# A change to a kernel

A Trainium2 kernel in Tile for eight cores. Each change is traced through the code before it is run; then its result is given, and at the end why.

## The inputs

From the reference program:

~~~python
D_MODEL = 1024
BATCH = 1
SEQ = 2048
DEPTH = 1
CTX_LEN = 256
GRID_W = 64
HG_HEADS = 8
HG_HEAD_DIM = 128
HG_WIDTH = HG_HEADS * HG_HEAD_DIM
CONV_GROUPS = 8
CONV_WIDTH = 1024
CONV_K = 3
MIX_WIDTH = HG_WIDTH + CONV_WIDTH
HG_COLS = 5 * HG_WIDTH
CONV_COLS = 4 * CONV_WIDTH
IN_COLS = HG_COLS + CONV_COLS
CHUNK = 64
EPS = 1e-6
kernel_name = 'hymba_hgrn2_shortconv_prefix_dit'
_drawn_inputs = setup_float32
def setup_float32(seed: int = 0) -> dict:
    key = jax.random.key(0)
    ks = jax.random.split(key, 13)
    f32 = jnp.float32
    x = jax.random.normal(ks[0], (BATCH, SEQ, D_MODEL), f32)
    c = jax.random.normal(ks[1], (BATCH, D_MODEL), f32)
    ctx = jax.random.normal(ks[2], (BATCH, CTX_LEN, D_MODEL), f32)
    c_ctx = jax.random.normal(ks[3], (D_MODEL,), f32)
    norm_w = 1.0 + 0.02 * jax.random.normal(ks[4], (DEPTH, D_MODEL), f32)
    w_ada = 0.5 * D_MODEL ** -0.5 * jax.random.normal(ks[5], (DEPTH, D_MODEL, 3 * D_MODEL), f32)
    b_ada = 0.02 * jax.random.normal(ks[6], (DEPTH, 3 * D_MODEL), f32)
    w_in = D_MODEL ** -0.5 * jax.random.normal(ks[7], (DEPTH, D_MODEL, IN_COLS), f32)
    hg_lb_logits = 0.1 * jax.random.normal(ks[8], (2, DEPTH + 1, HG_WIDTH), f32)
    hg_onorm_w = 1.0 + 0.02 * jax.random.normal(ks[9], (DEPTH, HG_HEAD_DIM), f32)
    conv_w = CONV_K ** -0.5 * jax.random.normal(ks[10], (DEPTH, CONV_K, CONV_WIDTH), f32)
    w_out = MIX_WIDTH ** -0.5 * jax.random.normal(ks[11], (DEPTH, MIX_WIDTH, D_MODEL), f32)
    final_norm_w = 1.0 + 0.02 * jax.random.normal(ks[12], (D_MODEL,), f32)
    return {'x': x, 'c': c, 'ctx': ctx, 'c_ctx': c_ctx, 'norm_w': norm_w, 'w_ada': w_ada,
            'b_ada': b_ada, 'w_in': w_in, 'hg_lb_logits': hg_lb_logits, 'hg_onorm_w': hg_onorm_w,
            'conv_w': conv_w, 'w_out': w_out, 'final_norm_w': final_norm_w}
def setup_float32(seed=0):
    import zlib
    import numpy as np
    out = dict(_drawn_inputs(seed))
    spreads = {}
    factors = {'ctx': 64.0,
     'c_ctx': 64.0,
     'norm_w': 6.53,
     'b_ada': 2.905,
     'hg_lb_logits': 33.684,
     'hg_onorm_w': 64.0,
     'final_norm_w': 8.357}
    for name, (base, spread) in spreads.items():
        noise = np.random.default_rng([zlib.crc32(name.encode()), seed]).standard_normal(out[name].shape)
        drawn = base * np.exp(spread * noise) if base else spread * noise
        out[name] = __import__('jax').numpy.asarray(drawn.astype(out[name].dtype))
    for name, factor in factors.items():
        out[name] = (out[name] * factor).astype(out[name].dtype)
    return out
def setup_inputs():
    return {k: jnp.asarray(v).astype(jnp.bfloat16) for k, v in setup_float32(0).items()}
~~~

## The kernel

This version passes the check below. Parts that the changes do not touch are left out, as marked.

~~~python
from concourse import mybir
import concourse.bass as bass
from concourse.masks import make_identity
from concourse.libnrt import (
    PhysicalAddress,
    get_dma_mask_from_physical,
    logical_to_physical_core_id,
)
BF = mybir.dt.bfloat16
F32 = mybir.dt.float32
I32 = mybir.dt.int32
U16 = mybir.dt.uint16
A = mybir.AluOpType
# ... lines 14 to 16 left out
GROUPS = [list(range(8))]
# ... lines 18 to 24 left out
def kernel(tc, ins, outs):
    nc = tc.nc
    out = outs[0]
    V, G, S, PE, SY = nc.vector, nc.gpsimd, nc.scalar, nc.tensor, nc.sync
    pid = SY.partition_id()
    with (
        tc.sbuf_pool(name="cst", bufs=1) as cst,
        tc.sbuf_pool(name="wk", bufs=1) as wk,
        tc.psum_pool(name="psum", bufs=2) as pp,
    ):
        def bank(tag, name, dt=F32, n=512):
            return pp.tile([128, n], dt, name=name, tag=tag)
        S.preload_act_table_set("silu_and_others")
        crow = cst.tile([16, 128], BF, name="crow")
        rows = cst.tile([19, 128], BF, name="rows")
        S.dma_start(out=crow[0:8, :], in_=ins["c"][0].rearrange("(k p) -> k p", p=128))
        SY.dma_start(out=crow[8:16, :], in_=ins["c_ctx"][:].rearrange("(k p) -> k p", p=128))
        wada = cst.tile([128, 8, 384], BF, name="wada", tag="ycv0")
        S.dma_start(out=wada[:], in_=ins["w_ada"][0].rearrange("(k p) c -> p k c", p=128))
        SY.dma_start(out=rows[16:19, :], in_=ins["b_ada"][0].rearrange("(k p) -> k p", p=128))
        G.dma_start(out=rows[0:8, :], in_=ins["norm_w"][0].rearrange("(k p) -> k p", p=128))
        G.dma_start(out=rows[8:12, :], in_=ins["hg_lb_logits"][:, :, :].rearrange("a b p -> (a b) p"))
        G.dma_start(out=rows[12:15, :], in_=ins["conv_w"][0])
        G.dma_start(out=rows[15:16, :], in_=ins["hg_onorm_w"][:, :])
        xo = [cst.tile([128, 1024], BF, name=f"xo{h}") for h in range(2)]
        xc = cst.tile([32, 1024], BF, name="xc", tag="xc")
        for h in range(2):
            for gg in range(2):
                SY.dma_start(out=xo[h][64 * gg:64 * gg + 64, :],
                             in_=ins["x"][0, bass.ds(pid * 64 + 512 * (2 * h + gg), 64), :])
        SY.dma_start(out=xc[:], in_=ins["ctx"][0, bass.ds(pid * 32, 32), :])
        W = [cst.tile([128, 8, 128], BF, name=f"W{j}", tag=f"W{j}") for j in range(9)]
        wv = ins["w_in"][0].rearrange("(k p) (j c) -> p j k c", p=128, j=9)
        wo = [None] + [cst.tile([128, 4, 1024], BF, name=f"wo{q_}") for q_ in range(1, 4)]
        wos = cst.tile([128, 3, 4, 128], BF, name="wos", tag="KT8", bufs=2)
        wos0 = cst.tile([128, 4, 128], BF, name="wos0")
        woc = ins["w_out"][0].rearrange("(q k p) c -> p q k c", p=128, k=4)
        def load_w(j, after=None):
            if after is not None:
                V.tensor_copy(out=W[j][0:1, 0, 0:1], in_=after)
            return SY.dma_start(out=W[j][:], in_=wv[:, j, :, bass.ds(pid * 128, 128)])
        load_w(2)
        ident = cst.tile([128, 128], BF, name="ident")
        make_identity(nc, ident[:])
        ones = cst.tile([128, 128], BF, name="ones")
        V.memset(ones[:], 1.0)
        mhalf = cst.tile([128, 4], F32, name="mhalf")
        V.memset(mhalf[:], -0.5)
        ip = cst.tile([128, 32], I32, name="ip")
        it = cst.tile([128, 32], I32, name="it")
        G.iota(ip[:], pattern=[[0, 32]], base=0, channel_multiplier=1)
        G.iota(it[:], pattern=[[1, 32]], base=0, channel_multiplier=0)
        V.tensor_scalar(out=ip[:], in0=ip[:], scalar1=31, scalar2=None, op0=A.bitwise_and)
        V.tensor_tensor(out=ip[:], in0=ip[:], in1=it[:], op=A.bitwise_xor)
        masks = cst.tile([128, 5, 32], U16, name="masks")
        for l in range(5):
            V.tensor_scalar(out=masks[:, l, :], in0=ip[:], scalar1=float(1 << l), scalar2=None, op0=A.is_ge)
        startup = tc.manual_schedule(engines={mybir.EngineType.PE, mybir.EngineType.Activation, mybir.EngineType.DVE})
        startup.__enter__()
        pc0 = bank("tp", "pc0", BF, 1024)
        PE.transpose(pc0[:, 0:16], crow[:, :], ident[0:16, 0:16])
        sc = cst.tile([128, 2, 8], BF, name="sc")
        S.activation(out=sc[:].rearrange("p a k -> p (a k)"), in_=pc0[:, 0:16], func=AF.Silu)
        pada = bank("tp", "pada")
        for b in range(3):
            for k in range(8):
                PE.matmul(pada[:, 2 * b:2 * b + 2], lhsT=wada[:, k, b * 128:(b + 1) * 128],
                          rhs=sc[:, :, k], start=(k == 0), stop=(k == 7))
        pcol = bank("lv", "pcol", BF, 1024)
        PE.transpose(pcol[:, 0:19], rows[:, :], ident[0:19, 0:19])
        cols = cst.tile([128, 35], F32, name="cols")
        V.tensor_copy(out=cols[:, 16:35], in_=pcol[:, 0:19])
        ada1 = cst.tile([128, 3, 2], F32, name="ada1")
        ada = cst.tile([128, 8, 6], F32, name="ada")
        V.tensor_tensor(out=ada1[:], in0=pada[:, 0:6].rearrange("p (b v) -> p b v", b=3),
                        in1=cols[:, 32:35].unsqueeze(2).broadcast_to([128, 3, 2]), op=A.add)
        load_w(3, ada1[0:1, 0, 0:1])
        hT = [cst.tile([128, 8, 512 if g < 4 else 256], BF, name=f"hT{g}", tag=f"hT{g}") for g in range(5)]
        acc = tc.collective(replica_groups=GROUPS, shared_outs=[ada[:]] + [t[:] for t in hT + wo[1:]], sems=9)
        cc = acc.__enter__()
        inc = cc.remote_dma_broadcast_einops(
            ada[:], ada1[:].rearrange("p b v -> p (b v)"), remote_sem=cc.sems[5], repeat="R p f -> S p R f")
        cc.wait_inc(cc.sems[5], inc, acquire=[ada[:]])
        ssq = cst.tile([128, 3], F32, name="ssq")
        rr = cst.tile([128, 3], F32, name="rr")
        junk = cst.tile([128, 1024], BF, name="junk")
        hs = [cst.tile([128, 8, 2, 64], BF, name=f"hs{h}", tag=f"hs{h}") for h in range(2)] + [cst.tile([128, 8, 32], BF, name="hs2")]
        def stats(h):
            n = 128 if h < 2 else 32
            x = (xo + [xc])[h]
            S.activation(out=junk[0:n, :], in_=x[:], func=AF.Square, accum_out=ssq[0:n, h:h + 1])
            sl = slice(h, h + 1)
            G.tensor_scalar(out=rr[0:n, sl], in0=ssq[0:n, sl], scalar1=1.0 / 1024, scalar2=EPS, op0=A.mult, op1=A.add)
            G.tensor_tensor(out=rr[0:n, sl], in0=rr[0:n, sl], in1=mhalf[0:n, 0:1], op=A.pow)
            dg = wk.tile([128, 128], BF, name="dg", tag="dg", bufs=2)
            V.tensor_scalar(out=dg[0:n, 0:n], in0=ident[0:n, 0:n], scalar1=rr[0:n, sl], scalar2=None, op0=A.mult)
            pts = []
            for b in range(2):
                pt = bank("pj" if h == 0 else "cj" if h == 1 else "tp", f"pt{h}b{b}")
                for k in range(4):
                    PE.matmul(pt[:, k * n:(k + 1) * n], lhsT=x[:, (4 * b + k) * 128:(4 * b + k + 1) * 128],
                              rhs=dg[0:n, 0:n], start=True, stop=True)
                pts.append(pt)
            return pts
        def evac(h, pts):
            n, v = (128, 0) if h < 2 else (32, 1)
            for k in range(8):
                i = pts[k // 4][:, (k % 4) * n:(k % 4 + 1) * n]
                if h < 2:
                    i = i.rearrange("p (g t) -> p g t", g=2)
                    o = hs[h][:, k]
                else:
                    o = hs[h][:, k, :]
                if k < 4:
                    V.tensor_scalar(out=o, in0=i, scalar1=gs[:, v, k:k + 1],
                                    scalar2=sh[:, v, k:k + 1], op0=A.mult, op1=A.add)
                else:
                    S.activation(out=o, in_=i, func=AF.Identity, scale=gs[:, v, k:k + 1], bias=sh[:, v, k:k + 1])
        def share(g):
            src = hs[g // 2][:, :, g % 2, :] if g < 4 else hs[2][:]
# ... lines 145 to 156 stand in the diff
            n = NCH[h]
            T.append([cst.tile([128, 2, 128 >> l, n], F32, name=f"T{h}{l}", tag=f"T{n}_{l}", bufs=2 if l == 7 else 1) for l in range(8)])
            th.append([T[h][0][:, d] for d in range(2)])
            T16.append([cst.tile([128, 2, 128 >> l, n], BF, name=f"Tb{h}{l}", tag=f"Tb{n}_{l}") for l in range(7)])
            K.append(cst.tile([128, 2, 128, n], BF, name=f"K{h}"))
            VT.append(cst.tile([128, n, 128], BF, name=f"VT{h}"))
            if h < 2:
                Q.append(cst.tile([128, 2, 128, n], BF, name=f"Q{h}"))
# ... lines 165 to 201 stand in the diff
            t = T16[h][l][:].rearrange("p d (b e) c -> p d b e c", e=2)
            dT, dA = d
            nb = 64 >> l
            a = x[:, dA, :, e]
            return V.tensor_tensor(out=a, in0=a,
                            in1=t[:, dT, :, 1 - e, :].unsqueeze(2).broadcast_to([128, nb, c, n]), op=A.mult)
        def update(h, l):
            scale_blocks(h, l, K[h], (0, 0), 0)
            scale_blocks(h, l, K[h], (1, 1), 1)
            if h < 2:
                scale_blocks(h, l, Q[h], (0, 1), 1)
                return scale_blocks(h, l, Q[h], (1, 0), 0)
        def interleaved(arr, l, j, ch):
            c = 1 << l
            full = arr[:]
            pstride = full.ap[0][0]
            off = full.offset + (32 * j) * 8 + ch
            return bass.AP(full.tensor, off, [[pstride, 128], [2 * c * 8, 16 // c], [128 * 8 + c * 8, 2], [8, c]])
        def merged(arr, l):
            c = 1 << l
            full = arr[:]
            x = cst.tile([128, 128, 8], BF, name="X", tag=f"hs{l % 2}")
            S.activation(
                out=x[:].rearrange("p (b e i) c -> p b e (i c)", e=2, i=c), func=AF.Copy,
                in_=bass.AP(full.tensor, full.offset,
# ... lines 227 to 233 stand in the diff
            kd = cst.tile([128, 128, 8], BF, name="kd", tag="xc")
            V.tensor_tensor(out=kd[:], in0=K[h][:, 0], in1=K[h][:, 1], op=A.add)
            ps = bank("lv", f"lvd{h}")
            for ch in range(8):
                for j in range(4):
# ... lines 239 to 250 stand in the diff
                                  rhs=interleaved(Q[h], l, j, ch), start=True, stop=True, tile_position=(0, 32 * j))
# ... lines 252 to 260 stand in the diff
                    b = slice(32 * j, 32 * j + 32)
                    o = slice(32 * (j ^ 1), 32 * (j ^ 1) + 32)
                    PE.matmul(ps[b, 32 * ch:32 * ch + 32], lhsT=K[h][:, j & 1, b, ch], rhs=Q[h][:, (j & 1) ^ 1, o, ch],
                              start=True, stop=True, tile_position=(0, 32 * j))
            for j in range(4):
                b = slice(32 * j, 32 * j + 32)
# ... lines 267 to 272 stand in the diff
                    b = slice(32 * j, 32 * j + 32)
                    e = j // 2
                    o = slice(64 * (1 - e), 64 * (1 - e) + 64)
                    PE.matmul(ps[b, 64 * ch:64 * ch + 64], lhsT=K[h][:, e, b, ch], rhs=Q[h][:, 1 - e, o, ch],
                              start=True, stop=True, tile_position=(0, 32 * j))
            for e in range(2):
# ... lines 279 to 285 stand in the diff
            for d in range(2):
                ps = bank("tp", f"kt{h}{d}", BF, 1024)
                for ch in range(n):
                    PE.transpose(ps[:, ch * 128:(ch + 1) * 128], K[h][:, d, :, ch], ident[:])
                S.activation(out=KT[h][:, d].rearrange("p c k -> p (c k)"), in_=ps[:, 0:128 * n], func=AF.Copy)
        St = [[cst.tile([128, 8, 128], BF, name=f"St{d}{h}") for h in range(2)] for d in range(2)]
        sctx = cst.tile([128, 2, 128], BF, name="sctx")
        def state(d, c):
            return St[d][c // 8][:, c % 8, :]
        def ubank(d, chunks):
            ps = bank(("tp", "pj")[d], f"u{d}c{chunks[0]}")
            for i, c in enumerate(chunks):
                h, ch = (2, c - 16) if c >= 16 else (c // 8, c % 8)
                PE.matmul(ps[:, 128 * i:128 * i + 128], lhsT=KT[h][:, d, ch, :], rhs=VT[h][:, ch, :], start=True, stop=True)
            return ps
        def decay(d, c):
            h, ch = (2, c - 16) if c >= 16 else (c // 8, c % 8)
            return T[h][7][:, d, 0, ch:ch + 1]
        def ctx_states():
            for d in range(2):
                order = ((16, 17), (17, 16))[d]
                ps = ubank(d, order)
                V.tensor_copy(out=sctx[:, d, :], in_=ps[:, 0:128])
                V.scalar_tensor_tensor(out=state(d, 0 if d == 0 else 15), in0=sctx[:, d, :], scalar=decay(d, order[1]),
                                       in1=ps[:, 128:256], op0=A.mult, op1=A.add)
        def chain(plan):
            banks = [ubank(d, ch) for d, ch in plan]
            for i in range(4):
                for (d, ch), ps in zip(plan, banks):
                    c = ch[i]
                    nx = c + 1 if d == 0 else c - 1
                    if 0 <= nx <= 15:
                        V.scalar_tensor_tensor(out=state(d, nx), in0=state(d, c), scalar=decay(d, c),
                                               in1=ps[:, 128 * i:128 * i + 128], op0=A.mult, op1=A.add)
        yhg = [cst.tile([128, 8, 128], BF, name=f"yhg{h}") for h in range(2)]
        ycv = [cst.tile([128, 8, 128], BF, name=f"ycv{h}", tag=f"ycv{h}") for h in range(2)]
        sg = [cst.tile([128, 512], BF, name=f"sg{g}", tag=f"sg{g}") for g in range(4)]
        def slot(y, g):
            return y[g // 2][:, :, 64 * (g % 2):64 * (g % 2) + 64]
        def byrank(a):
            return a.rearrange("p (r i) -> p r i", i=64)
        def outputs(g):
            h, c0 = g // 2, 4 * (g % 2)
            po = bank("lv" if g >= 2 else "pj", f"po{g}")
            for i in range(4):
                ch, c = c0 + i, 4 * g + i
                o = po[:, i * 128:(i + 1) * 128]
# ... lines 333 to 338 stand in the diff
            for i in range(4):
                PE.matmul(p2[:, i:i + 1], lhsT=sq[:, 128 * i:128 * i + 128], rhs=ones[:, 0:1], start=True, stop=True)
# ... lines 341 to 351 stand in the diff
            V.scalar_tensor_tensor(out=y1[:], in0=po[:], scalar=cols[:, 31:32], in1=rs_[:], op0=A.mult, op1=A.mult)
            V.tensor_tensor(out=slot(yhg, g), in0=byrank(y1[:]), in1=byrank(sg[g][:]), op=A.mult)
        up = [cst.tile([128, 8, 66], BF, name=f"up{i}") for i in range(2)]
        for u in up:
# ... lines 356 to 389 stand in the diff
        warm = bank("lv", "warm")
        for _ in range(10):
            PE.matmul(warm[:, 0:128], lhsT=ones[:], rhs=ones[:], start=True, stop=True)
        adav = ada[:].rearrange("p r (b v) -> p v (r b)", v=2)
        gs = cst.tile([128, 2, 8], F32, name="gs")
        sh = cst.tile([128, 2, 8], F32, name="sh")
        for v in range(2):
            V.scalar_tensor_tensor(out=gs[:, v, :], in0=adav[:, v, 8:16], scalar=1.0,
                                   in1=cols[:, 16:24], op0=A.add, op1=A.mult)
            V.tensor_copy(out=sh[:, v, :], in_=adav[:, v, 0:8])
        fa = cst.tile([128, 2], F32, name="fa")
        fb = cst.tile([128, 2], F32, name="fb")
        dl = cst.tile([128, 2], F32, name="dl")
        lg = cols[:, 24:28].rearrange("p (a b) -> p a b", b=2)
        V.tensor_tensor(out=dl[:], in0=lg[:, :, 0], in1=lg[:, :, 1], op=A.subtract)
        S.activation(out=dl[:], in_=dl[:], func=AF.Tanh, scale=0.5)
        V.tensor_scalar(out=fb[:], in0=dl[:], scalar1=-0.25, scalar2=0.25, op0=A.mult, op1=A.add)
        V.tensor_scalar(out=fa[:], in0=dl[:], scalar1=0.25, scalar2=0.75, op0=A.mult, op1=A.add)
        evac(0, p0)
        i0, i1 = share(0), share(1)
        load_w(0, hs[0][0:1, 7, 0, 0:1])
        load_w(1, hs[0][0:1, 7, 0, 0:1])
        for _ in range(36):
            PE.matmul(warm[:, 0:128], lhsT=ones[:], rhs=hs[0][:, 7].rearrange("p g t -> p (g t)"), start=True, stop=True)
        evac(1, p1)
        evac(2, p2)
        i2, i3, i4 = share(2), share(3), share(4)
        startup.__exit__(None, None, None)
        for j in (4, 7, 5, 8, 6):
            wl = load_w(j, hs[2][0:1, 7, 0:1])
        fnw = cst.tile([128, 1024], BF, name="fnw")
        V.tensor_copy(out=wos0[0:1, 0, 0:1], in_=hs[2][0:1, 7, 0:1])
        V.tensor_copy(out=wos[0:1, 0, 0, 0:1], in_=hs[2][0:1, 7, 0:1])
        for q_ in range(4):
# ... lines 424 to 508 stand in the diff
                        V.tensor_scalar(out=s2[:, 2:3], in0=s2[:, 0:1], scalar1=1.0 / 1024, scalar2=EPS, op0=A.mult, op1=A.add)
                V.tensor_scalar(out=s2[:, 3:4], in0=s2[:, 1:2], scalar1=1.0 / 1024, scalar2=s2[:, 2:3], op0=A.mult, op1=A.add)
                G.tensor_tensor(out=s2[:, 3:4], in0=s2[:, 3:4], in1=mhalf[:, 0:1], op=A.pow)
                for c in range(2):
                    cs = slice(512 * c, 512 * c + 512)
                    fo = cst.tile([128, 512], BF, name=f"fo{h}{c}", tag=f"sg{2 * h + c}")
                    V.scalar_tensor_tensor(out=fo[:], in0=pc[c][:], scalar=s2[:, 3:4], in1=fnw[:, cs], op0=A.mult, op1=A.mult)
                    r_ = fcc.sems[2 * h + c]
                    for arm in tc.SwitchCoreId([mybir.EngineType.Pool], n=128):
                        r = arm.logical % 8
                        base = arm.logical - r
                        t = logical_to_physical_core_id(base)
                        pa = PhysicalAddress.from_phys(t)
                        m = get_dma_mask_from_physical(int(arm) % 128, t)
                        fcc.remote_dma(fin[h][c][:, r, :], fo[:], remote_sem=r_, pid=pa.pnc, routing_id=pa.rid,
                                      dma_engine_mask=m)
                        if r == 0 and c == 1:
                            tot = sum(bin(get_dma_mask_from_physical(logical_to_physical_core_id(base + s), t)).count("1")
                                      for s in range(8))
                            for cc_ in range(2):
                                fcc.wait_inc(fcc.sems[2 * h + cc_], tot, acquire=[fin[h][cc_][:]])
                with tc.If(pid == 0):
                    for c in range(2):
                        for gg in range(2):
# ... lines 533 to 535 stand in the diff
~~~

## The check

Each version is built for the chip and then run in the instruction-level simulator with its race detector on. The run must end, and the outputs must be finite and agree with the reference within bounds. A version can fail by a data race, a semaphore race, a deadlock, NaN or inf, wrong values, a read of memory that it has not written, or a refusal by the build. The simulator fills memory that was never written with NaN and refuses most reads of bytes that still belong to an earlier tile. Tile gives a tile its slot at its first write; tiles of one tag take their slots in the order in which the code first writes them, while other ready work may be reordered; a deadlock over slots is found when the kernel is built. The race detector takes semaphore waits and drains, with what follows from them, as order. Queue order serves between TensorE's matmuls and transposes, except in the row-tile case below; on another engine it does not order a compute instruction's write after an earlier compute instruction's read, whatever the distance. It also counts as data races, when nothing orders them, two engines on one PSUM bank and 32-partition quadrant, reads included; two matmuls from different row tiles of one tiling mode into one bank and quadrant; and two Pool instructions in which different Q7 cores both read or both write the same 16 partitions, the cores being counted from each operand's start partition. A wait on an engine's compute instruction covers its earlier compute instructions. Most reads of SBUF or PSUM bytes last written under another tensor's name are refused, padding included.

## Change 1, to the kernel above

~~~diff
--- before.py
+++ after.py
@@ -145,12 +145,6 @@
             return cc.remote_dma_broadcast_einops(hT[g][:], src, remote_sem=cc.sems[g], repeat="R p k t -> S p k (R t)")
         def arrive(g, inc):
             cc.wait_inc(cc.sems[g], inc, acquire=[hT[g][:]])
-        def proj(j, g, tag):
-            n = 512 if g < 4 else 256
-            ps = bank(tag, f"pj{j}g{g}")
-            for k in range(8):
-                PE.matmul(ps[:, 0:n], lhsT=W[j][:, k, :], rhs=hT[g][:, k, :], start=(k == 0), stop=(k == 7))
-            return ps
         NCH = (8, 8, 2)
         th, T, T16, K, Q, q, VT = [], [], [], [], [], [], []
         for h in range(3):
@@ -165,37 +159,61 @@
                 q.append(cst.tile([128, 128, n], BF, name=f"q{h}", tag="q", bufs=2))
         def place(g):
             return (g // 2, 4 * (g % 2), 4) if g < 4 else (2, 0, 2)
-        def zproj(g):
+        pend, ready = [], []
+        def block(tag, name, steps, evac):
+            while sum(t == tag for t, _, _ in pend) > 1:
+                flush(1)
+            ps = bank(tag, name)
+            for u in steps(ps):
+                u()
+                yield
+            pend.append((tag, name, lambda: evac(ps)))
+        def flush(n=None):
+            for _ in range(len(pend) if n is None else n):
+                _, name, ev = pend.pop(0)
+                ev()
+                ready.append(name)
+        def cols_of(j, g):
+            n = 512 if g < 4 else 256
+            def steps(ps):
+                return [lambda k=k: PE.matmul(ps[:, 0:n], lhsT=W[j][:, k, :], rhs=hT[g][:, k, :],
+                                              start=(k == 0), stop=(k == 7)) for k in range(8)]
+            return steps
+        def zblock(g, d):
             h, c0, n = place(g)
-            for d in range(2):
-                ps = proj(2 + d, g, "pj")
-                S.activation(out=th[h][d][:, :, c0:c0 + n].rearrange("p t c -> p c t"),
+            def evac(ps):
+                f = th[h][d][:, :, c0:c0 + n]
+                S.activation(out=f.rearrange("p t c -> p c t"),
                              in_=ps[:, 0:128 * n].rearrange("p (c t) -> p c t", t=128), func=AF.Tanh, scale=0.5)
-                f = th[h][d][:, :, c0:c0 + n]
                 S.activation(out=f, in_=f, func=AF.Identity, scale=fb[:, d:d + 1], bias=fa[:, d:d + 1])
-        def qproj(g):
+            return block("pj", f"z{g}{d}", cols_of(2 + d, g), evac)
+        def qblock(g):
             h, c0, n = place(g)
-            ps = proj(0, g, "pj")
-            S.activation(out=q[h][:, :, c0:c0 + n].rearrange("p t c -> p c t"),
-                         in_=ps[:].rearrange("p (c t) -> p c t", t=128), func=AF.Copy)
-        def vproj(g):
+            def evac(ps):
+                S.activation(out=q[h][:, :, c0:c0 + n].rearrange("p t c -> p c t"),
+                             in_=ps[:].rearrange("p (c t) -> p c t", t=128), func=AF.Copy)
+            return block("pj", f"q{g}", cols_of(0, g), evac)
+        def vblock(g):
             h, c0, n = place(g)
-            ps = bank("pj", f"pj1g{g}")
-            for i in range(n):
-                for k in range(8):
-                    mm = PE.matmul(ps[:, i * 128:(i + 1) * 128], lhsT=hT[g][:, k, 128 * i:128 * i + 128],
-                                   rhs=W[1][:, k, :], start=(k == 0), stop=(k == 7))
-            S.activation(out=VT[h][:, c0:c0 + n, :].rearrange("p c v -> p (c v)"), in_=ps[:, 0:128 * n], func=AF.Copy)
-            return mm
-        def fprep(h):
+            def steps(ps):
+                def unit(i, k0):
+                    for k in range(k0, k0 + 4):
+                        PE.matmul(ps[:, i * 128:(i + 1) * 128], lhsT=hT[g][:, k, 128 * i:128 * i + 128],
+                                  rhs=W[1][:, k, :], start=(k == 0), stop=(k == 7))
+                return [lambda i=i, k0=k0: unit(i, k0) for i in range(n) for k0 in (0, 4)]
+            def evac(ps):
+                S.activation(out=VT[h][:, c0:c0 + n, :].rearrange("p c v -> p (c v)"), in_=ps[:, 0:128 * n], func=AF.Copy)
+            return block("pj", f"v{g}", steps, evac)
+        def kprep(h):
             for d in range(2):
                 V.tensor_scalar(out=K[h][:, d], in0=th[h][d], scalar1=-1.0, scalar2=1.0, op0=A.mult, op1=A.add)
+        def tree(h):
             for l in range(7):
-                S.activation(out=T16[h][l][:], in_=T[h][l][:], func=AF.Copy)
                 src = T[h][l][:].rearrange("p d (b e) c -> p (d b) e c", e=2)
-                node = G.tensor_tensor(out=T[h][l + 1][:].rearrange("p d b c -> p (d b) c"),
-                                       in0=src[:, :, 0, :], in1=src[:, :, 1, :], op=A.mult)
-            return node
+                G.tensor_tensor(out=T[h][l + 1][:].rearrange("p d b c -> p (d b) c"),
+                                in0=src[:, :, 0, :], in1=src[:, :, 1, :], op=A.mult)
+        def cast(h, l):
+            S.activation(out=T16[h][l][:], in_=T[h][l][:], func=AF.Copy)
         def scale_blocks(h, l, arr, d, e):
             n, c = NCH[h], 1 << l
             x = arr[:, :, :, :].rearrange("p m (b e i) c -> p m b e i c", e=2, i=c)
@@ -227,7 +245,7 @@
                             [[full.ap[0][0], 128], [2 * c * 8, 64 // c], [128 * 8 + c * 8, 2], [1, 8 * c]]))
             return x
         At = []
-        def intra(h):
+        def intra(h, nf):
             At.append(cst.tile([128, 8, 128], BF, name=f"At{h}"))
             at = At[h]
             D = wk.tile([128, 8, 32], BF, name="D", tag="D", bufs=2)
@@ -239,12 +257,15 @@
                     b = slice(32 * j, 32 * j + 32)
                     PE.matmul(ps[b, 32 * ch:32 * ch + 32], lhsT=kd[:, b, ch], rhs=q[h][:, b, ch],
                               start=True, stop=True, tile_position=(0, 32 * j))
+            x = merged(K[h], 0)
+            cast(h, 1)
             S.activation(out=D[:].rearrange("p c t -> p (c t)"), in_=ps[:, 0:256], func=AF.Copy)
             V.tensor_tensor(out=Q[h][:, 1], in0=q[h][:], in1=T16[h][0][:, 0], op=A.mult)
             V.tensor_tensor(out=Q[h][:, 0], in0=q[h][:], in1=T16[h][0][:, 1], op=A.mult)
             for l in range(5):
+                flush()
+                fill(nf)
                 ps = bank("lv", f"lv{l}h{h}")
-                x = merged(K[h], l)
                 for ch in range(8):
                     for j in range(4):
                         PE.matmul(ps[32 * j:32 * j + 32, 32 * ch:32 * ch + 32], lhsT=x[:, 32 * j:32 * j + 32, ch],
@@ -252,9 +273,16 @@
                 V.copy_predicated(out=D[:], mask=masks[:, l, :].unsqueeze(1).broadcast_to([128, 8, 32]),
                                   data=ps[:, 0:256].rearrange("p (c t) -> p c t", t=32))
                 update(h, l)
+                if l < 4:
+                    x = merged(K[h], l + 1)
+                if l < 5:
+                    cast(h, l + 2)
+                yield l
             for j in range(4):
                 b = slice(32 * j, 32 * j + 32)
                 V.tensor_copy(out=at[b, :, b], in_=D[b, :, :])
+            flush()
+            fill(nf)
             ps = bank("lv", f"lv5h{h}")
             for ch in range(8):
                 for j in range(4):
@@ -267,6 +295,9 @@
                 o = slice(32 * (j ^ 1), 32 * (j ^ 1) + 32)
                 S.activation(out=at[b, :, o], in_=ps[b, 0:256].rearrange("p (c t) -> p c t", t=32), func=AF.Copy)
             update(h, 5)
+            yield 5
+            flush()
+            fill(nf)
             ps = bank("lv", f"lv6h{h}")
             for ch in range(8):
                 for j in range(4):
@@ -279,7 +310,8 @@
                 b = slice(64 * e, 64 * e + 64)
                 o = slice(64 * (1 - e), 64 * (1 - e) + 64)
                 S.activation(out=at[b, :, o], in_=ps[b, :].rearrange("p (c t) -> p c t", t=64), func=AF.Copy)
-            return update(h, 6)
+            update(h, 6)
+            yield 6
         KT = [cst.tile([128, 2, n, 128], BF, name=f"KT{h}", tag=f"KT{n}", bufs=1 if n == 2 else 2) for h, n in enumerate(NCH)]
         def ktrans(h):
             n = NCH[h]
@@ -333,6 +365,7 @@
                 PE.matmul(o, lhsT=VT[h][:, ch, :], rhs=At[h][:, ch, :], start=True, stop=False)
                 PE.matmul(o, lhsT=state(0, c), rhs=Q[h][:, 1, :, ch], start=False, stop=False)
                 PE.matmul(o, lhsT=state(1, c), rhs=Q[h][:, 0, :, ch], start=False, stop=True)
+            yield
             sq = wk.tile([128, 512], BF, name="sq", tag="sq", bufs=2)
             S.activation(out=sq[:], in_=po[:], func=AF.Square)
             p2 = bank("tp", f"pss{g}")
@@ -341,11 +374,13 @@
             r4 = wk.tile([128, 4], F32, name="r4", tag="r4", bufs=2)
             V.tensor_scalar(out=r4[:], in0=p2[:, 0:4], scalar1=1.0 / 128, scalar2=EPS, op0=A.mult, op1=A.add)
             G.tensor_tensor(out=r4[:], in0=r4[:], in1=mhalf[:], op=A.pow)
+            yield
             pr = bank("lv" if g >= 2 else "pj", f"pr{g}")
             d4 = wk.tile([128, 4, 128], BF, name="d4", tag="d4", bufs=1)
             for i in range(4):
                 V.tensor_scalar(out=d4[:, i, :], in0=ident[:], scalar1=r4[:, i:i + 1], scalar2=None, op0=A.mult)
             PE.matmul(pr[:], lhsT=ones[:], rhs=d4[:].rearrange("p i t -> p (i t)"), start=True, stop=True)
+            yield
             rs_ = wk.tile([128, 512], BF, name="rs_", tag="sq", bufs=2)
             S.activation(out=rs_[:], in_=pr[:], func=AF.Copy)
             y1 = wk.tile([128, 512], BF, name="y1", tag="y1", bufs=1)
@@ -356,34 +391,40 @@
             V.memset(u[:, :, 0:1], 0.0)
             V.memset(u[:, :, 65:66], 0.0)
         def conv(g):
-            ps = proj(7, g, "cj")
             cg = wk.tile([128, 512], BF, name="cg", tag="cg", bufs=2)
-            S.activation(out=cg[:], in_=ps[:], func=AF.Copy)
-            ps = proj(5, g, "cj")
+            sl = wk.tile([128, 512], BF, name="sl", tag="sl", bufs=2)
             u = up[g % 2]
-            V.tensor_tensor(out=u[:, :, 1:65], in0=ps[:].rearrange("p (r w) -> p r w", w=64),
-                            in1=cg[:].rearrange("p (r w) -> p r w", w=64), op=A.mult)
             a = [wk.tile([128, 8, 64], BF, name=f"cva{t}", tag=f"cva{t}", bufs=1) for t in range(3)]
-            for t in range(3):
-                V.tensor_scalar(out=a[t][:], in0=u[:, :, t:t + 64], scalar1=cols[:, 28 + t:29 + t], scalar2=None, op0=A.mult)
-            V.tensor_tensor(out=a[0][:], in0=a[0][:], in1=a[1][:], op=A.add)
-            V.tensor_tensor(out=a[0][:], in0=a[0][:], in1=a[2][:], op=A.add)
-            ps = proj(8, g, "cj")
-            sl = wk.tile([128, 512], BF, name="sl", tag="sl", bufs=2)
-            S.activation(out=sl[:], in_=ps[:], func=AF.Silu)
-            ps = proj(6, g, "cj")
-            bv = wk.tile([128, 512], BF, name="bv", tag="bv", bufs=2)
-            V.tensor_tensor(out=bv[:], in0=ps[:], in1=a[0][:].rearrange("p r w -> p (r w)"), op=A.mult)
-            V.tensor_tensor(out=slot(ycv, g), in0=byrank(bv[:]), in1=byrank(sl[:]), op=A.mult)
+            def e_cg(ps):
+                S.activation(out=cg[:], in_=ps[:], func=AF.Copy)
+            def e_h(ps):
+                V.tensor_tensor(out=u[:, :, 1:65], in0=ps[:].rearrange("p (r w) -> p r w", w=64),
+                                in1=cg[:].rearrange("p (r w) -> p r w", w=64), op=A.mult)
+                for t in range(3):
+                    V.tensor_scalar(out=a[t][:], in0=u[:, :, t:t + 64], scalar1=cols[:, 28 + t:29 + t], scalar2=None, op0=A.mult)
+                V.tensor_tensor(out=a[0][:], in0=a[0][:], in1=a[1][:], op=A.add)
+                V.tensor_tensor(out=a[0][:], in0=a[0][:], in1=a[2][:], op=A.add)
+            def e_gate(ps):
+                S.activation(out=sl[:], in_=ps[:], func=AF.Silu)
+            def e_bg(ps):
+                bv = wk.tile([128, 512], BF, name="bv", tag="bv", bufs=2)
+                V.tensor_tensor(out=bv[:], in0=ps[:], in1=a[0][:].rearrange("p r w -> p (r w)"), op=A.mult)
+                V.tensor_tensor(out=slot(ycv, g), in0=byrank(bv[:]), in1=byrank(sl[:]), op=A.mult)
+                if g % 2:
+                    send(1, g // 2)
+            for j, ev in ((7, e_cg), (5, e_h), (8, e_gate), (6, e_bg)):
+                yield from block("cj", f"c{j}g{g}", cols_of(j, g), ev)
         def gate(g):
-            ps = proj(4, g, "cj")
-            return S.activation(out=sg[g][:], in_=ps[:], func=AF.Silu)
+            def evac(ps):
+                S.activation(out=sg[g][:], in_=ps[:], func=AF.Silu)
+            return block("cj", f"g{g}", cols_of(4, g), evac)
         yar = [[cst.tile([128, 8, 128], BF, name=f"yar{b}{h}", tag=f"W{2 * b + h}") for h in range(2)] for b in range(2)]
-        def a2a(b, h):
-            sem = ycc.sems[2 * b + h]
-            n = ycc.remote_dma_broadcast_einops(yar[b][h][:], (yhg, ycv)[b][h][:], remote_sem=sem,
-                                                rearrange="R p S f -> S p R f")
-            ycc.wait_inc(sem, n, acquire=[yar[b][h][:]])
+        def send(b, h):
+            incs[b, h] = ycc.remote_dma_broadcast_einops(yar[b][h][:], (yhg, ycv)[b][h][:], remote_sem=ycc.sems[2 * b + h],
+                                                         rearrange="R p S f -> S p R f")
+        def recv(b, h):
+            ycc.wait_inc(ycc.sems[2 * b + h], incs[b, h], acquire=[yar[b][h][:]])
+        incs = {}
         p0 = stats(0)
         p1 = stats(1)
         p2 = stats(2)
@@ -424,85 +465,153 @@
             SY.dma_start(out=wos[:, q_ - 1] if q_ else wos0[:], in_=woc[:, q_, :, bass.ds(pid * 128, 128)])
         with tc.issue_after(wl.ins):
           SY.dma_start(out=fnw[:], in_=ins["final_norm_w"][:].unsqueeze(0).broadcast_to([128, 1024]))
-        for g, i in enumerate((i0, i1, i2, i3, i4)):
-            arrive(g, i)
-        def halfproj(h):
-            for p in (zproj, qproj, vproj):
-                p(2 * h)
-                mm = p(2 * h + 1)
-            return mm
-        mm0 = halfproj(0)
-        tree0 = fprep(0)
-        dve0 = intra(0)
-        halfproj(1)
-        zproj(4)
-        vproj(4)
-        tree1 = fprep(1)
         gcol = cst.tile([128, 1], F32, name="gcol")
         SY.dma_start(out=gcol[:], in_=ada[:].rearrange("p r f -> p (r f)")[:, bass.ds(pid * 2 + 32, 1)])
+        order = tc.manual_schedule(engines={mybir.EngineType.PE, mybir.EngineType.Activation, mybir.EngineType.Pool})
+        order.__enter__()
+        arrive(0, i0)
+        arrive(1, i1)
+        def work():
+            for g in (0, 1):
+                for d in range(2):
+                    yield from zblock(g, d)
+            for g in (0, 1):
+                yield from qblock(g)
+            for g in (0, 1):
+                yield from vblock(g)
+            for g in (2, 3):
+                for d in range(2):
+                    yield from zblock(g, d)
+            for g in (2, 3):
+                yield from qblock(g)
+            for g in (2, 3):
+                yield from vblock(g)
+            for d in range(2):
+                yield from zblock(4, d)
+            yield from vblock(4)
+            for g in (2, 3, 0, 1):
+                yield from gate(g)
+            for g in (2, 3, 0, 1):
+                yield from conv(g)
+        stream = work()
+        def fill(n):
+            for _ in range(n):
+                next(stream, None)
+        def until(name):
+            while name not in ready:
+                if not any(nm == name for _, nm, _ in pend):
+                    next(stream, None)
+                else:
+                    flush()
+        until("z11")
+        kprep(0)
+        cast(0, 0)
+        tree(0)
+        until("q1")
+        arrive(2, i2)
+        arrive(3, i3)
+        arrive(4, i4)
+        started = False
+        for l in intra(0, 6):
+            if not started and "z31" in ready:
+                started = True
+                kprep(1)
+                tree(1)
+        until("z31")
+        if not started:
+            kprep(1)
+            tree(1)
+        until("q3")
+        cast(1, 0)
         dgf = wk.tile([128, 128], BF, name="dgf")
-        with tc.issue_after(dve0.ins):
-            V.tensor_scalar(out=dgf[:], in0=ident[:], scalar1=gcol[:, 0:1], scalar2=None, op0=A.mult)
+        V.tensor_scalar(out=dgf[:], in0=ident[:], scalar1=gcol[:, 0:1], scalar2=None, op0=A.mult)
         gbc = cst.tile([128, 128], BF, name="gbc")
         pg = bank("tp", "pg")
-        with tc.issue_after(mm0.ins):
-            PE.matmul(pg[:, 0:128], lhsT=ones[:], rhs=dgf[:], start=True, stop=True)
+        PE.matmul(pg[:, 0:128], lhsT=ones[:], rhs=dgf[:], start=True, stop=True)
         S.activation(out=gbc[:], in_=pg[:, 0:128], func=AF.Copy)
-        with tc.issue_after(dve0.ins):
-            V.tensor_tensor(out=wos[:].rearrange("p q k c -> p (q k) c"), in0=wos[:].rearrange("p q k c -> p (q k) c"),
-                            in1=gbc[:].unsqueeze(1).broadcast_to([128, 12, 128]), op=A.mult)
-            V.tensor_tensor(out=wos0[:], in0=wos0[:], in1=gbc[:].unsqueeze(1).broadcast_to([128, 4, 128]), op=A.mult)
-        with tc.issue_after(tree1.ins):
-            iw = [cc.remote_dma_broadcast_einops(wo[q_][:], wos[:, q_ - 1], remote_sem=cc.sems[5 + q_],
-                                                 repeat="R p k c -> S p k (R c)") for q_ in (1, 2, 3)]
-            for q_ in (1, 2, 3):
-                cc.wait_inc(cc.sems[5 + q_], iw[q_ - 1], acquire=[wo[q_][:]])
-        acc.__exit__(None, None, None)
-        intra(1)
-        tree2 = fprep(2)
+        wo[0] = cst.tile([128, 4, 1024], BF, name="wo0", tag="T8_0")
+        ctx_done = False
+        for l in intra(1, 6):
+            if l == 0:
+                V.tensor_tensor(out=wos[:].rearrange("p q k c -> p (q k) c"), in0=wos[:].rearrange("p q k c -> p (q k) c"),
+                                in1=gbc[:].unsqueeze(1).broadcast_to([128, 12, 128]), op=A.mult)
+                V.tensor_tensor(out=wos0[:], in0=wos0[:], in1=gbc[:].unsqueeze(1).broadcast_to([128, 4, 128]), op=A.mult)
+            if not ctx_done and "v4" in ready:
+                ctx_done = True
+                kprep(2)
+                tree(2)
+                iw = [cc.remote_dma_broadcast_einops(wo[q_][:], wos[:, q_ - 1], remote_sem=cc.sems[5 + q_],
+                                                     repeat="R p k c -> S p k (R c)") for q_ in (1, 2, 3)]
+                for q_ in (1, 2, 3):
+                    cc.wait_inc(cc.sems[5 + q_], iw[q_ - 1], acquire=[wo[q_][:]])
+                acc.__exit__(None, None, None)
+                ybl = tc.collective(replica_groups=GROUPS, shared_outs=[t[:] for y in yar for t in y] + [wo[0][:]], sems=5)
+                ycc = ybl.__enter__()
+                iw0 = ycc.remote_dma_broadcast_einops(wo[0][:], wos0[:], remote_sem=ycc.sems[4], repeat="R p k c -> S p k (R c)")
+                ycc.wait_inc(ycc.sems[4], iw0, acquire=[wo[0][:]])
+        assert ctx_done
         for l in range(7):
+            cast(2, l) if l < 7 else None
             update(2, l)
+        flush()
+        fill(8)
+        ktrans(0)
+        flush()
+        fill(6)
         ktrans(2)
+        flush()
+        fill(6)
+        ktrans(1)
+        flush()
+        fill(4)
         ctx_states()
-        ktrans(0)
         chain([(0, (0, 1, 2, 3))])
+        flush()
+        fill(4)
         chain([(0, (4, 5, 6, 7))])
-        for g in (2, 3, 0, 1):
-            last = gate(g)
-        ktrans(1)
+        flush()
+        fill(4)
         chain([(1, (15, 14, 13, 12)), (0, (8, 9, 10, 11))])
+        flush()
+        fill(6)
         chain([(1, (11, 10, 9, 8)), (0, (12, 13, 14, 15))])
-        wo[0] = cst.tile([128, 4, 1024], BF, name="wo0", tag="T8_0")
-        ybl = tc.collective(replica_groups=GROUPS, shared_outs=[t[:] for y in yar for t in y] + [wo[0][:]], sems=5)
-        ycc = ybl.__enter__()
-        iw0 = ycc.remote_dma_broadcast_einops(wo[0][:], wos0[:], remote_sem=ycc.sems[4], repeat="R p k c -> S p k (R c)")
-        ycc.wait_inc(ycc.sems[4], iw0, acquire=[wo[0][:]])
-        for g in (2, 3):
-            outputs(g)
-        a2a(0, 1)
+        flush()
+        fill(6)
+        def run(gens, nf):
+            gens = list(gens)
+            while gens:
+                for it in list(gens):
+                    if next(it, "end") == "end":
+                        gens.remove(it)
+                flush()
+                fill(nf)
+        run([outputs(2), outputs(3)], 6)
+        send(0, 1)
         chain([(1, (7, 6, 5, 4))])
+        flush()
+        fill(4)
         chain([(1, (3, 2, 1, 0))])
-        for g in (1, 0):
-            outputs(g)
-        a2a(0, 0)
-        for g in (2, 3, 0, 1):
-            conv(g)
-            if g % 2:
-                a2a(1, g // 2)
+        flush()
+        fill(6)
+        run([outputs(1), outputs(0)], 6)
+        send(0, 0)
+        until("c6g1")
+        for b, h in ((1, 1), (0, 1), (0, 0), (1, 0)):
+            recv(b, h)
         ybl.__exit__(None, None, None)
         fin = [[cst.tile([128, 8, 512], BF, name=f"fin{h}{c}", tag=f"hT{2 * h + c}") for c in range(2)] for h in range(2)]
         with tc.collective(replica_groups=GROUPS, shared_outs=[fin[h][c][:] for h in range(2) for c in range(2)], sems=4) as fcc:
             for h in (1, 0):
-                pc = [bank("lv" if h else "tp", f"pc{h}{c}") for c in range(2)]
+                pc = [bank("cj" if h else "tp", f"pc{h}{c}") for c in range(2)]
                 s2 = wk.tile([128, 4], F32, name="s2", tag="s2", bufs=2)
-                for b in (1, 0):
+                for b in ((1, 0) if h else (0, 1)):
                     for c in range(2):
                         cs = slice(512 * c, 512 * c + 512)
-                        if b:
+                        if b == h:
                             PE.matmul(pc[c][:], lhsT=ident[:], rhs=xo[h][:, cs], start=True, stop=False)
                         for r in range(8):
                             PE.matmul(pc[c][:], lhsT=yar[b][h][:, r, :], rhs=wo[2 * b + r // 4][:, r % 4, cs],
-                                      start=False, stop=(b == 0 and r == 7))
+                                      start=False, stop=(b != h and r == 7))
                 for c in range(2):
                     S.activation(out=junk[:, 512 * c:512 * c + 512], in_=pc[c][:], func=AF.Square, accum_out=s2[:, c:c + 1])
                     if c == 0:
@@ -533,3 +642,4 @@
                             SY.dma_start(out=out[0, 512 * (2 * h + gg):512 * (2 * h + gg) + 512,
                                                  512 * c:512 * c + 512].rearrange("(r i) c -> i r c", i=64),
                                          in_=fin[h][c][64 * gg:64 * gg + 64, :, :])
+        order.__exit__(None, None, None)
~~~

### Trace

1. The diff, in order.
 - `proj` goes; `pend`, `ready`, `block`, `flush`, `cols_of` arrive. PSUM tags "pj" and "cj", two slots each.
 - `zproj`/`qproj`/`vproj` become `zblock`/`qblock`/`vblock`, which write th, q and VT in deferred evacuations.
 - `fprep` splits into `kprep`, `tree`, `cast` (K, T, T16).
 - `intra(h, nf)` becomes a generator with `flush(); fill(nf)` before each level; tag "lv", and X on tags hs0/hs1.
 - `outputs` gains three `yield`s: po, p2, pr, d4, rs_.
 - `conv` and `gate` become block streams; `a2a` splits into `send` and `recv`.
 - The main section is rewritten under `order = tc.manual_schedule(...)` for PE, Activation and Pool; `run` interleaves two `outputs`.
 - The tail puts h=1's `pc` on "cj", changes the order of b for h=0, and moves the start/stop flags.

2. `block`: can a third "pj" tile be asked for while two are unread? `while sum(t == tag ...) > 1: flush(1)` comes before `bank`. At v0's start, pend holds q0 and q1; one flush emits q0's evacuation, and v0's first matmul then takes q0's slot. At most one block is open, because the stream is a single generator. This closes.

3. `until("q1")`: the `next` that appends q1 also runs v0's first unit. Seven v0 units, eight of v1, and 32 for z20, z21, z30, z31 remain: 47, with the append on the 48th. `intra(0, 6)` fills 7 × 6 = 42, so "z31" is not ready inside that loop; `until("z31")` finishes it, and `kprep(1)` and `tree(1)` follow. Could `tree(1)` take the T8_l slots before `cast(0, l)` reads them? `cast(0, 6)` is emitted at l=4 of `intra(0)`, before `tree(1)`. T[1][0] is written by z20's evacuation, after `kprep(0)`, `cast(0, 0)` and `tree(0)` were emitted. This closes.

4. T16 is one slot per level for h=0 and h=1. `cast(1, 0)` follows the whole of `intra(0)`. `cast(h, l + 2)` for l=0..4 gives levels 2..6; level 1 comes before the loop and level 0 before `intra`. Each `update(h, l)` therefore has its T16 written first.

5. `assert ctx_done`: after `until("q3")` one v2 unit has run. There remain 7 + 8 + 8 + 8 + 4 = 35 units, and the 36th `next` appends v4. Fills before lv0..lv4 give 30, the one before lv5 gives 36, and the flush before lv6 marks "v4" ready. The loop body at `yield 6` sees it, so the assertion holds. The wos scaling was emitted at l == 0, before its broadcast.

6. Slot reuse by the second collective: yar takes W0..W3, whose readers are the z, q and v blocks; v4 is the last of them, emitted before `ybl`. wo0 takes T8_0; `kprep(1)`, `cast(1, 0)` and `tree(1)` precede it. KT8 has two slots: wos, KT[0], then KT[1], which needs wos released; its broadcasts precede `ktrans(1)`. These close.

7. `intra`'s "lv" banks: lvd0 is read by the D copy and lv0 by `copy_predicated`. Each level's bank has its reader emitted before the bank two later is written, so two slots suffice.

8. `run([outputs(2), outputs(3)], 6)`: by hand, with "lv" holding two slots (`bufs=2`, bank tiles of 512 fp32 = 2 KiB).
 - Round 1: `outputs(2)` executes `po = bank("lv" if g >= 2 else "pj", f"po{g}")`, its matmuls, and `yield`. `outputs(3)` does the same. po2 and po3 now hold both "lv" slots once earlier level banks are freed.
 - Round 2: each squares its po into sq, and p2 on "tp" gives r4. The Activation reads of po here are not the last.
 - Round 3: `outputs(2)` executes `pr = bank("lv" if g >= 2 else "pj", f"pr{g}")` and `PE.matmul(pr[:], ...)`. This is a third "lv" tile.
 Who frees a slot? The last reader of po2 is `V.scalar_tensor_tensor(out=y1[:], in0=po[:], ..., in1=rs_[:], ...)`, in round 4. It needs rs_, written by `S.activation(out=rs_[:], in_=pr[:], ...)`, which needs pr2's matmul.

9. Can po3 be released instead? Its last reader is y1 of g=3, which needs rs_ of g=3, which needs pr3's matmul. That matmul is another "lv" first write, placed after pr2 in code order and on the same PE queue held to program order. So pr2 waits for po2 or po3, and each of those waits for pr2 or pr3. No other instruction reads po, and none of the fills touches "lv". The cycle is closed whatever the timing.

10. Did the passing code meet this? There `outputs(2)` ran to its end before `outputs(3)`: po2 and pr2 fill two slots, y1 is emitted, and po3 then takes a freed slot. The interleaving in `run` removes that. `run([outputs(1), outputs(0)], 6)` repeats the pattern on "pj" with po1, po0 and then pr1.

11. sq and rs_ share tag "sq" with two slots. sq of g=2 and g=3 are read by the p2 matmuls in round 2, so rs_ can follow; this pair is not the fault.

12. The tail: for h=1 the identity matmul starts at b=1, and stop falls on b=0, r=7; for h=0 start is at b=0 and stop at b=1, r=7. Each group has one start in its bank, which is what the Trainium skill's PSUM page asks for. pc on "cj" follows the last conv, c6g1, flushed by `until("c6g1")`. The `recv` calls follow all four `send`s, c6g1's flush having issued the last of them. Nothing fails earlier here.

13. Weighing: the stream, casts, trees and collectives close on the printed lines. The "lv" cycle of po2, po3 and pr2 is certain on every schedule, and slot deadlocks are found while the kernel is built, so it would be met before any simulated race or value. The forecast is a deadlock over PSUM slots.

Verdict before the run: it deadlocks (chance of passing: 3 in 100).

### Result

The version deadlocked.

~~~text
concourse.bass_interp.DeadlockException: Deadlock detected!
Tile d4_1750 (needed by I-1751, InstTensorScalarPtr from kernel.py::381) is waiting for a slot of tag 'd4' (without tag= or offset=, a tile's tag is its name) of pool 'wk' (bufs=1); all of that tag's slots are held by d4_1743.
Tile pr2_1742 (needed by I-1748, InstMatmult from kernel.py::382) is waiting for a slot of tag 'lv' of pool 'psum' (bufs=2); all of that tag's slots are held by po2_1676, po3_1689.
If the tiles on a line above must be live at the same time, raise bufs= for their tag or give some of them another tag.
Core 0, ins I-1755, InstMatmult from kernel.py::382 deadlocked waiting for instruction I-1752, InstTensorScalarPtr from kernel.py::381 to complete in instruction I-1755
Core 0, ins I-1755, InstMatmult from kernel.py::382 deadlocked waiting for instruction I-1753, InstTensorScalarPtr from kernel.py::381 to complete in instruction I-1755
Core 0, ins I-1755, InstMatmult from kernel.py::382 deadlocked waiting for instruction I-1748, InstMatmult from kernel.py::382 to start in instruction I-1755
Core 0, ins I-1756, InstMatmult from kernel.py::179 deadlocked waiting for instruction I-1755, InstMatmult from kernel.py::382 to start in instruction I-1756
Core 0, ins I-1763, InstMatmult from kernel.py::179 deadlocked waiting for instruction I-1756, InstMatmult from kernel.py::179 to start in instruction I-1763
Core 0, ins I-1764, InstMatmult from kernel.py::179 deadlocked waiting for instruction I-1763, InstMatmult from kernel.py::179 to start in instruction I-1764
Core 0, ins I-1766, InstMatmult from kernel.py::179 deadlocked waiting for instructi
~~~

## Trying a fix

Steps 8 to 10 found this. `pr2_1742` wants an "lv" slot while `po2_1676` and `po3_1689` hold both; `d4_1750` only waits behind `d4_1743`, whose reader is I-1748. `pr` needs another tag at both `run` calls, and "tp" is free after `r4`.

~~~diff
--- before.py
+++ after.py
@@ -376,5 +376,5 @@
             G.tensor_tensor(out=r4[:], in0=r4[:], in1=mhalf[:], op=A.pow)
             yield
-            pr = bank("lv" if g >= 2 else "pj", f"pr{g}")
+            pr = bank("tp", f"pr{g}")
             d4 = wk.tile([128, 4, 128], BF, name="d4", tag="d4", bufs=1)
             for i in range(4):
~~~

In round 3 the two "tp" slots hold only the p2 banks, whose sole reader is the r4 instruction of round 2, so pr of both generators gets a slot without y1. Then d4 passes from one to the other, rs_ follows and y1 frees po. The pair on "pj" is mended by the same line. PSUM stays at eight banks. The risk is a second fault later in the rewritten order or the tail, not yet simulated. Chance of passing: 69 in 100.

The patched version passed the check.

The run confirms that `pr` on "tp" ends the deadlock, with `run` still interleaving; the patched version was not run on a chip. It cures the fault for the check, without added waits inside a `run`; later "tp" banks now also wait for `rs_`. "`pr` needs another tag" is too strong: by the same count, moving one po of each `run` to "tp" would also serve, though that was not run. The "pj" case was never seen failing, and the same line covers it.

## Why change 1 failed

The pool and the message give a tag of `psum` two slots; in Tile a tile keeps its slot until its last access, read or write, and the first writes of one tag follow code order. Two generators that advance together must not fill a tag with tiles whose last readers all depend on tiles of that tag that are still to be given a slot. Here the last reader of po2 depends on pr2, and that of po3 on pr3, which comes after pr2 in that order. Before the change, `outputs(2)` ran to its end before `outputs(3)`, so pr2 came before po3 in that order and only po2 stayed live beside it.

On a chip. The build stops while the instructions are being ordered, so no program exists and nothing reaches a chip.

The trace in hindsight. Steps 8 and 9 decided it, and the message confirms them.

One clause in step 9 is false: "No other instruction reads po". `S.activation(out=sq[:], in_=po[:], func=AF.Square)` also reads it, as step 8 had stated; the `y1` instruction is only the last reader. The cycle stands.

The recounts hold: 47 units and a 48th call in step 3 against 7 × 6 = 42, and 35 units with the append on the 36th in step 5. The single `d4` slot, which the message lists as a further wait, was not examined.

Step 10's second case, po1, po0 and pr1 on "pj", was never reached by a run; the patched version lacks it, since pr sits on "tp" for every g. The pass also supports steps 2 to 7, 11 and 12.

To carry over. When sequential calls become interleaved generators, count per tag the tiles that are live across each `yield` together with the next one requested, and where they exceed the slots, check that the last reader of some held tile depends neither on that requested tile nor on a later tile of the same tag.
